# Transformer block with two token mixers and a convolutional gated feed-forward

A Trainium2 kernel in raw Bass, and a series of changes to it. Each change is traced through the code, then its result is given.

The weights arrive as a stream of units in four slots; the scalar engine rounds each unit into `w_hi`, the vector engine forms the remainder `w_lo`, and the tensor engine multiplies high and low parts in three matmuls per tile of 128 rows. `phase1_body` walks 22 units per head, two per projection tile, and between the units all three engines run the head's norms, scores, gates and recurrence, each in a fixed slot `p`. The engines are joined only by counting semaphores: `w_hi_ready` and `w_ready` pass the splits on, `unit_done` frees weight slots, and `tile_out` says that a bank has been emptied. Later phases merge the two mixers through gates, add the residual, and run a gated feed-forward with a short convolution. Many work buffers share addresses, so in this kernel a value is safe only while a semaphore wait holds back the next writer of its bytes.

## The inputs

The reference program's inputs, by name, type and shape:

~~~text
x: float32 [1, 512, 2048]
g_mix: float32 [1, 2048]
w_in: float32 [1, 2048, 11264]
g_q: float32 [1, 128]
g_k: float32 [1, 128]
lb_logits: float32 [2, 1024]
g_hg_out: float32 [1, 128]
p_a: float32 [1, 1024, 2048]
p_b: float32 [1, 1024, 2048]
w_o: float32 [1, 2048, 2048]
g_ffn: float32 [1, 2048]
w_up: float32 [1, 2048, 11264]
conv_w: float32 [1, 3, 11264]
conv_b: float32 [1, 11264]
w_down: float32 [1, 5632, 2048]
~~~

## The kernel

This version passes the check below. Parts that the changes do not touch are left out, as marked.

~~~python
import numpy as np
import concourse.bass as bass
from concourse import mybir
F32 = mybir.dt.float32
F32R = mybir.dt.float32r
I32 = mybir.dt.int32
ALU = mybir.AluOpType
ACT = mybir.ActivationFunctionType
P = 128
SEQ = 512
DM = 2048
KT = DM // P
HEADS = 8
FF = 5632
FT = FF // P
EPS = 1e-6
SCALE = float(P) ** -0.5
MASKED = -(2.0 ** 100)
UK = 8
UC = UK * P
WSLOTS = 4
LEAD = 3
NB = SEQ // P
LEVELS = 7
HEAD_UNITS = 22
HEAD_TILES = 11
HEADS_PER_BODY = 2
# ... lines 28 to 31 left out
GROUP = 4
GROUPS = FT // GROUP
UP_UNITS = 4 * GROUP
DOWN_UNITS = KT // 2
# ... lines 36 to 39 left out
GROUP_UNITS = UP_UNITS + DOWN_UNITS
UNITS = START4 + GROUPS * GROUP_UNITS
LAST_DOWN = UNITS - DOWN_UNITS
# ... lines 43 to 46 left out
GROUP_TILES = 2 * GROUP + KT
TILES_LAST = TILES_BODY4 + (GROUPS - 1) * GROUP_TILES
ROW = [0, 512, 896, 1152, 1280]
P_MIX, P_FFN, P_CONV = 0, KT, 2 * KT
P_LB0 = P_CONV + 2 * FT * 4
P_LB1 = P_LB0 + HEADS
P_GQ = P_LB1 + HEADS
P_GK, P_GH = P_GQ + 1, P_GQ + 2
NPAR = P_GQ + 3
DVE_STEPS1, ACT_STEPS1 = 110, 12
class Steps:
    def __init__(self, eng, sem):
        self.eng, self.sem, self.base, self.n = eng, sem, 0, 0
    def did(self, ins):
        ins.then_inc(self.sem, 1)
        self.n += 1
    def wait(self, back=0):
        self.eng.wait_ge(self.sem, self.base + (self.n - back))
def build_program(nc, x_t, wstream, params, out_t):
    gates_dram = nc.dram_tensor("gates_scratch", (KT, 2, P, SEQ), F32, kind="Internal").ap()
    h_dram = nc.dram_tensor("h_scratch", (P, KT * SEQ), F32, kind="Internal").ap()
    base = (nc.sbuf_base + 63) // 64 * 64
    T = SEQ * 4
    def sb(name, cols, at, dt=F32):
        return nc.alloc_sbuf_tensor_at(name, [P, cols], dt, offset=base + at)
# ... lines 72 to 94 left out
    NZ = ROW[4]
# ... lines 96 to 101 left out
    S = sb("S", NB * SEQ, at)
# ... lines 103 to 105 left out
    suf = sb("suf", SEQ, at + NB * T + 4 * 6 * P + 2 * T)
    assert at + NB * T + 4 * 6 * P + 3 * T <= R4
    tile = [R4 + j * T for j in range(12)]
    qn, kn, v_in, v_tok = (sb(n, SEQ, tile[j]) for j, n in enumerate(("qn", "kn", "v_in", "v_tok")))
    sq, ms, rs, tmp, r_tok, og = (sb(n, SEQ, tile[4 + j]) for j, n in
                                  enumerate(("sq", "ms", "rs", "tmp", "r_tok", "og")))
    g_out = [sb(f"g_out{j}", SEQ, tile[10 + j]) for j in range(2)]
    g_in = [sb(f"g_in{j}", 2 * SEQ, tile[2 * j]) for j in range(2)]
    xr = [sb(f"xr{j}", SEQ, tile[j]) for j in range(2)]
    hb = [sb(f"hb{j}", SEQ, tile[10 + j]) for j in range(2)]
    PAD = 2
    a_pad = [sb("a_gate", SEQ + PAD, tile[0]), sb("a_val", SEQ + PAD, tile[0] + T + 32)]
    y_gate, y_val = sb("y_gate", SEQ, tile[3]), sb("y_val", SEQ, tile[4])
# ... lines 119 to 123 left out
    gq_s = sb("gq_s", 1, c0)
    wait_cell = sb("wait_cell", 1, c0 + 32)
    c0 += 64
    ident = sb("ident", P, c0)
    ones = sb("ones", P, c0 + 4 * P)
    ntri_r = sb("ntri_r", P, c0 + 8 * P, F32R)
    nones_r = sb("nones_r", P, c0 + 12 * P, F32R)
    ident_r = sb("ident_r", P, c0 + 16 * P, F32R)
    nmask_r = sb("nmask_r", P, c0 + 20 * P, F32R)
    lmask = sb("lmask", LEVELS * 64, c0 + 24 * P)
    assert base + c0 + 24 * P + 4 * LEVELS * 64 <= nc.sbuf_usable_end
    ntri, nones, nmask = (sb(n, P, tile[j]) for j, n in enumerate(("ntri", "nones", "nmask")))
    bank = [nc.alloc_psum_tensor(f"bank{j}", [P, SEQ], F32) for j in range(8)]
    Z = bank[2:6]
    misc_a, misc_b = bank[6], bank[7]
    BANKS2, BANKS3 = [2, 3, 4, 5], [6, 7, 0, 1]
    BANKS4 = [2, 3, 4, 5, 6, 7, 0, 1]
    sem = nc.alloc_semaphore
    w_in_slot = [sem(f"w_in_slot{j}") for j in range(WSLOTS)]
    w_hi_ready, w_ready = sem("w_hi_ready"), sem("w_ready")
    unit_done = sem("unit_done")
    tile_out = sem("tile_out")
    par_in = sem("par_in")
    x_arrived = [sem(f"x_arrived{j}") for j in range(4)]
    const_step, const_ready = sem("const_step"), sem("const_ready")
    u_hi_ready, u_ready, x_sq_ready = sem("u_hi_ready"), sem("u_ready"), sem("x_sq_ready")
    sumsq_ready, rms_sum, rms_ms, rms_rs, rms_step = (
        sem(n) for n in ("sumsq_ready", "rms_sum", "rms_ms", "rms_rs", "rms_step"))
    lb_exp, lb_max = sem("lb_exp"), sem("lb_max")
    sq_ready, ssq_done, ms_ready, rs_ready = sem("sq_ready"), sem("ssq_done"), sem("ms_ready"), sem("rs_ready")
    qk_ready, vt_done, vt_ready = sem("qk_ready"), sem("vt_done"), sem("vt_ready")
    z_done, log1p_ready, sp_ready = sem("z_done"), sem("log1p_ready"), sem("sp_ready")
    sp_hi_ready, sp_lo_ready, c_done, prob_ready = (
        sem("sp_hi_ready"), sem("sp_lo_ready"), sem("c_done"), sem("prob_ready"))
    mix_done, sig_ready, silu_done = sem("mix_done"), sem("sig_ready"), sem("silu_done")
    xl_ready, lev_done, sel_ready, cross_ready = (
# ... lines 160 to 175 left out
    def cols(t, j, n=SEQ):
        return t[:, bass.ds(j * n, n)] if not isinstance(j, int) else t[:, j * n:(j + 1) * n]
    def col(t, j):
        return t[:, bass.ds(j, 1)] if not isinstance(j, int) else t[:, j:j + 1]
    def diagonal(m):
        a = S[:, 0:1]
        if m == 0:
            return bass.AP(tensor=a.tensor, offset=a.offset, ap=[list(a.ap[0]), [SEQ + P, NB], [1, P]])
        return bass.AP(tensor=a.tensor, offset=a.offset + m,
                       ap=[list(a.ap[0]), [SEQ + P, NB], [2 * m, 64 // m], [1, m]])
    def halves(t, m, c=SEQ):
        return t[:, 0:c].rearrange("p (g two r) -> p g two r", two=2, r=m)
    LEVEL_AT = {0: (0, 0), 1: (0, 256), 2: (1, 0), 3: (1, 256), 4: (0, 0), 5: (0, 256), 6: (1, 0)}
    ROUND = [(0, 1, 2, 3), (4, 5, 6)]
    with nc.Block() as block:
        @block.sync
        def _(sp_):
            def load_unit(n, slot):
                sp_.dma_start(w_raw[:, slot * UC:(slot + 1) * UC], wstream[n, :, :]
                              if isinstance(n, int) else wstream[bass.ds(n, 1), :, :]
                              .rearrange("o p c -> (o p) c")).then_inc(w_in_slot[slot], 16)
            XC = KT * SEQ // 4
            for c in range(4):
                sp_.dma_start(x_in[:, c * XC:(c + 1) * XC], x_t[:, c * XC:(c + 1) * XC]).then_inc(x_arrived[c], 16)
                load_unit(c, c)
            with sp_.Fori(1, UNITS // WSLOTS) as r:
                for slot in range(WSLOTS):
                    sp_.wait_ge(w_ready, r * WSLOTS + (slot + 1 - WSLOTS))
                    load_unit(r * WSLOTS + slot, slot)
            for d in range(DOWN_UNITS):
                sp_.wait_ge(tile_out, 2 + TILES_LAST + 2 * d + 2)
                sp_.dma_start(out_t[:, 2 * d * SEQ:(2 * d + 2) * SEQ],
                              h_acc[:, 2 * d * SEQ:(2 * d + 2) * SEQ]).then_inc(out_stored, 16)
            sp_.wait_ge(out_stored, 16 * DOWN_UNITS)
        @block.gpsimd
        def _(pool):
            pool.dma_start(par[:, :], params).then_inc(par_in, 16)
            n = 0
            def step(ins):
                nonlocal n
                ins.then_inc(const_step, 1)
                n += 1
                pool.wait_ge(const_step, n)
            step(pool.memset(ones[:, :], 1.0))
            step(pool.memset(nones[:, :], -1.0))
# ... lines 221 to 244 left out
            def load_gates(c, j):
                src = gates_dram[c, :, :, :] if isinstance(c, int) else \
                    gates_dram[bass.ds(c, 1), :, :, :].rearrange("o a p c -> (o a) p c")
                pool.dma_start(g_in[j][:, :].rearrange("p (a c) -> p a c", a=2),
                               src.rearrange("a p c -> p a c")).then_inc(gate_in[j], 16)
# ... lines 250 to 255 left out
            for j in range(2):
                pool.wait_ge(m_raw_ready, KT)
                pool.dma_start(xr[j][:, :], x_t[:, j * SEQ:(j + 1) * SEQ]).then_inc(xr_in[j], 16)
            with pool.Fori(0, KT // 2 - 1) as r:
                for j in range(2):
                    pool.wait_ge(tile_out, r * 2 + (2 + TILES3 + j + 1))
                    pool.dma_start(cols(h_dram, r * 2 + j), hb[j][:, :]).then_inc(h_stored[j], 16)
                    pool.dma_start(xr[j][:, :], cols(x_t, r * 2 + (j + 2))).then_inc(xr_in[j], 16)
            for j in range(2):
                c = KT - 2 + j
# ... lines 266 to 272 left out
        def _(act):
            steps = Steps(act, act_step)
            def split_hi(n, slot, arrived):
                act.wait_ge(w_in_slot[slot], arrived)
                act.wait_ge(unit_done, n + 1)
                act.activation(w_hi[:, slot * UC:(slot + 1) * UC], w_raw[:, slot * UC:(slot + 1) * UC],
                               ACT.Copy).then_inc(w_hi_ready, 1)
            def split_ahead(start, i, body, p):
                q = p + LEAD
                if isinstance(i, int):
                    n = start + i * body + q
                    if n < UNITS:
                        split_hi(n, n % WSLOTS, 16 * (n // WSLOTS + 1))
                else:
                    assert start % WSLOTS == 0 and body % WSLOTS == 0
                    split_hi(i * body + (start + q), q % WSLOTS,
                             i * (16 * body // WSLOTS) + 16 * ((start + q) // WSLOTS + 1))
            act.wait_ge(par_in, 16)
            XC = KT * SEQ // 4
            def squares(c):
                act.activation(x_sq[:, c * XC:(c + 1) * XC], x_in[:, c * XC:(c + 1) * XC],
                               ACT.Square).then_inc(x_sq_ready, 1)
            for c in range(4):
                act.wait_ge(x_arrived[c], 16)
                for k in range(4 * c, 4 * c + 4):
                    act.activation(cols(u_hi, k), cols(x_in, k), ACT.Copy,
                                   scale=col(par, P_MIX + k)).then_inc(u_hi_ready, 1)
                if c < LEAD:
                    split_hi(c, c, 16)
                if c > 0:
                    squares(c - 1)
            squares(3)
            act.wait_ge(lb_max, 2)
            act.activation(lb[:, 0:2 * HEADS], lb[:, 2 * HEADS:4 * HEADS], ACT.Exp).then_inc(lb_exp, 1)
            def inv_sqrt_start(ready, value, done):
                act.wait_ge(ready, value)
                steps.did(act.activation(rs[:, :], ms[:, :], ACT.Ln))
                steps.wait()
                act.activation(rs[:, :], rs[:, :], ACT.Exp, scale=-0.5).then_inc(done, 1)
            def phase1_body(i):
                for hh in range(HEADS_PER_BODY):
                    def per(a, b):
                        return i * (HEADS_PER_BODY * a) + (hh * a + b)
                    def tile_ready(t):
                        act.wait_ge(tile_out, per(HEAD_TILES, 2 + t + 1))
                    for p in range(HEAD_UNITS):
                        split_ahead(0, i, BODY1, hh * HEAD_UNITS + p)
                        if p == 1:
                            if isinstance(i, int) and hh == 0:
                                inv_sqrt_start(rms_ms, 1, rms_rs)
                            tile_ready(0)
                            act.activation(sq[:, :], qn[:, :], ACT.Square).then_inc(sq_ready, 1)
                        if p == 3:
                            inv_sqrt_start(ms_ready, per(3, 1), rs_ready)
                            tile_ready(1)
                            act.activation(sq[:, :], kn[:, :], ACT.Square).then_inc(sq_ready, 1)
                        if p == 4:
                            inv_sqrt_start(ms_ready, per(3, 2), rs_ready)
                        if p == 6:
                            act.wait_ge(vt_done, per(2, 1))
                            act.activation(v_tok[:, :], misc_b[:, :], ACT.Copy).then_inc(vt_ready, 1)
                            act.wait_ge(z_done, per(1, 1))
                            for b in range(NB):
                                ins = act.activation(za[:, ROW[b]:ROW[b + 1]], Z[b][:, b * P:SEQ], ACT.Abs)
                            steps.did(ins)
                            steps.wait()
                            steps.did(act.activation(za[:, :], za[:, :], ACT.Exp, scale=-1.0))
                            steps.wait()
                            act.activation(za[:, :], za[:, :], ACT.Ln, bias=1.0).then_inc(log1p_ready, 1)
                        if p == 7:
                            act.wait_ge(sp_ready, per(1, 1))
                            act.activation(sp_hi[:, :], sp[:, :], ACT.Copy).then_inc(sp_hi_ready, 1)
                        if p == 9:
                            act.wait_ge(c_done, per(1, 1))
# ... lines 347 to 351 left out
                            tile_ready(4)
                            act.activation(rs[:, :], qn[:, :], ACT.Sigmoid).then_inc(sig_ready, 1)
                        if p == 10:
                            act.wait_ge(mix_done, per(2, 1))
                            act.activation(cols(y_raw, per(1, 0)), misc_a[:, :], ACT.Copy).then_inc(act_step, 1)
                            steps.n += 1
                        if p == 12:
                            act.wait_ge(vt_done, per(2, 2))
                            act.activation(v_tok[:, :], misc_b[:, :], ACT.Copy).then_inc(vt_ready, 1)
                        if p == 13:
                            tile_ready(6)
                            act.wait_ge(silu_done, per(2, 1))
                            act.activation(rs[:, :], og[:, :], ACT.Sigmoid).then_inc(sig_ready, 1)
                        if p == 15:
                            act.wait_ge(lev_done, per(2, 2))
                            act.activation(S[:, P:SEQ], Z[2][:, 0:3 * P], ACT.Copy)
                            act.activation(S[:, SEQ + 2 * P:2 * SEQ], Z[3][:, 0:2 * P], ACT.Copy)
                            act.activation(S[:, 2 * SEQ + 3 * P:3 * SEQ], Z[3][:, 2 * P:3 * P],
                                           ACT.Copy).then_inc(cross_ready, 1)
                        if p == 17:
                            act.wait_ge(mix_done, per(2, 2))
                            act.activation(cols(y_raw, per(1, HEADS)), misc_b[:, :], ACT.Copy)
                            act.activation(sq[:, :], misc_b[:, :], ACT.Square).then_inc(sq_ready, 1)
                        if p == 18:
                            inv_sqrt_start(ms_ready, per(3, 3), rs_ready)
            phase1_body(0)
            assert steps.n - 1 == ACT_STEPS1, steps.n
            with act.Fori(1, HEADS // HEADS_PER_BODY) as i:
                steps.base, steps.n = i * ACT_STEPS1, 1
# ... lines 381 to 383 left out
            YC = GROUP * SEQ
            for c in range(4):
                if c == 2:
                    act.wait_ge(yb_ready, HEADS)
                if c == 0:
                    steps.wait()
                act.activation(y_hi[:, c * YC:(c + 1) * YC], y_raw[:, c * YC:(c + 1) * YC],
                               ACT.Copy).then_inc(y_hi_ready, 1)
            with act.Fori(0, KT // 2) as i:
                for c in range(2):
                    for p in range(2):
# ... lines 395 to 398 left out
                        if p == 1:
                            act.wait_ge(m_raw_ready, i * 2 + (c + 1))
                            act.activation(cols(m_hi, i * 2 + c), cols(m_raw, i * 2 + c),
                                           ACT.Copy).then_inc(m_hi_ready, 1)
            with act.Fori(0, KT // 2) as i:
                for c in range(2):
                    for p in range(2):
                        split_ahead(START3, i, 2 * 2, 2 * c + p)
                        if p == 1:
# ... lines 408 to 410 left out
                            act.wait_ge(v_ready, i * 2 + (c + 1))
                            act.activation(sq[:, :], hb[c][:, :], ACT.Square).then_inc(h_sq_ready, 1)
            def conv_term(q, t_out, which, conv_col):
                act.wait_ge(tile_out, t_out)
                y = (y_gate, y_val)[which]
                act.activation(y[:, :], a_pad[which][:, PAD:PAD + SEQ], ACT.Identity,
                               scale=col(par, conv_col + 2), bias=col(par, conv_col + 3)).then_inc(conv_start, 1)
            def up_slot(p, par_g, q0, t0):
# ... lines 419 to 426 left out
                if r == 0 and f > 0:
                    k = par_g * GROUP + f - 1
                    act.wait_ge(s_raw_ready, q0 + f)
                    act.activation(cols(s_hi, k), cols(s_raw, k), ACT.Copy).then_inc(s_hi_ready, 1)
            for p in range(UP_UNITS):
                split_ahead(START4, 0, UP_UNITS, p)
# ... lines 433 to 446 left out
        def _(dve):
            steps = Steps(dve, dve_step)
            def split_lo(n, slot):
                dve.wait_ge(w_hi_ready, n + 1)
                dve.tensor_tensor(w_lo[:, slot * UC:(slot + 1) * UC], w_raw[:, slot * UC:(slot + 1) * UC],
                                  w_hi[:, slot * UC:(slot + 1) * UC].bitcast(F32), ALU.subtract).then_inc(w_ready, 1)
            def split_ahead(start, i, body, p):
                q = p + LEAD
                if isinstance(i, int):
                    n = start + i * body + q
                    if n < UNITS:
                        split_lo(n, n % WSLOTS)
                else:
                    split_lo(i * body + (start + q), q % WSLOTS)
# ... lines 461 to 463 left out
            steps.did(dve.tensor_tensor(lb[:, 0:HEADS], par[:, P_LB0:P_LB0 + HEADS],
                                        par[:, P_LB1:P_LB1 + HEADS], ALU.max))
            steps.wait()
            for j, at_ in enumerate((P_LB0, P_LB1)):
                dve.tensor_tensor(lb[:, (2 + j) * HEADS:(3 + j) * HEADS], par[:, at_:at_ + HEADS],
                                  lb[:, 0:HEADS], ALU.subtract).then_inc(lb_max, 1)
            XC = KT * SEQ // 4
            for c in range(4):
                if c == 3:
                    dve.wait_ge(x_sq_ready, 2)
                    steps.did(dve.tensor_tensor(x_sq[:, 0:XC], x_sq[:, 0:XC], x_sq[:, XC:2 * XC], ALU.add))
                for k in range(4 * c, 4 * c + 4):
                    dve.wait_ge(u_hi_ready, k + 1)
                    dve.scalar_tensor_tensor(out=cols(u_lo, k), in0=cols(x_in, k), scalar=col(par, P_MIX + k),
                                             in1=cols(u_hi, k).bitcast(F32), op0=ALU.mult,
                                             op1=ALU.subtract).then_inc(u_ready, 1)
                if c < LEAD:
                    split_lo(c, c)
            steps.wait()
            dve.wait_ge(x_sq_ready, 4)
            steps.did(dve.tensor_tensor(x_sq[:, 0:XC], x_sq[:, 0:XC], x_sq[:, 2 * XC:3 * XC], ALU.add))
            steps.wait()
            steps.did(dve.tensor_tensor(x_sq[:, 0:XC], x_sq[:, 0:XC], x_sq[:, 3 * XC:4 * XC], ALU.add))
            steps.wait()
            steps.did(dve.tensor_tensor(x_sq[:, 0:XC // 2], x_sq[:, 0:XC // 2], x_sq[:, XC // 2:XC], ALU.add))
            steps.wait()
            dve.tensor_tensor(sq[:, :], x_sq[:, 0:SEQ], x_sq[:, SEQ:2 * SEQ], ALU.add).then_inc(sumsq_ready, 1)
            dve.wait_ge(const_ready, 1)
            dve.tensor_copy(ident_r[:, :], ident[:, :])
            dve.tensor_copy(ntri_r[:, :], ntri[:, :])
            dve.tensor_copy(nones_r[:, :], nones[:, :])
            steps.did(dve.tensor_copy(nmask_r[:, :], nmask[:, :]))
            dve.wait_ge(lb_exp, 1)
            steps.did(dve.tensor_tensor(lb[:, 2 * HEADS:3 * HEADS], lb[:, 0:HEADS], lb[:, HEADS:2 * HEADS], ALU.add))
            steps.wait()
            steps.did(dve.reciprocal(lb[:, 3 * HEADS:4 * HEADS], lb[:, 2 * HEADS:3 * HEADS]))
            steps.wait()
            steps.did(dve.tensor_tensor(lb[:, 0:HEADS], lb[:, 0:HEADS], lb[:, 3 * HEADS:4 * HEADS], ALU.mult))
            steps.wait()
            steps.did(dve.tensor_scalar(lb[:, HEADS:2 * HEADS], lb[:, 0:HEADS], -1.0, 1.0, ALU.mult, ALU.add))
            STEPS0 = steps.n
            def mean_square(psum, width, done):
                dve.tensor_scalar(ms[:, :], psum[:, :], 1.0 / width, EPS, ALU.mult, ALU.add).then_inc(done, 1)
            def newton(st, out):
                st.did(dve.tensor_tensor(tmp[:, :], rs[:, :], rs[:, :], ALU.mult))
                st.wait()
                st.did(dve.tensor_tensor(tmp[:, :], tmp[:, :], ms[:, :], ALU.mult))
                st.wait()
                st.did(dve.tensor_scalar(tmp[:, :], tmp[:, :], -0.5, 1.5, ALU.mult, ALU.add))
                st.wait()
                st.did(dve.tensor_tensor(out, tmp[:, :], rs[:, :], ALU.mult))
                st.wait()
            rms_steps = Steps(dve, rms_step)
            def token_factor(k, psum):
                dve.wait_ge(rms_sum, k)
                mean_square(psum, DM, rms_ms)
                dve.wait_ge(rms_rs, k)
                newton(rms_steps, r_tok[:, :])
            def level(L):
                m = 1 << L
                X = halves(xl[:, L * SEQ:(L + 1) * SEQ], m)
                F_, G_ = halves(pre, m), halves(suf, m)
                Q, K = halves(qn, m), halves(kn, m)
# ... lines 527 to 534 left out
                steps.did(dve.tensor_tensor(X[:, :, 1, :], Q[:, :, 1, :], F_[:, :, 1, :], ALU.mult))
                steps.wait(1)
                steps.did(dve.tensor_tensor(F_[:, :, 1, :], F_[:, :, 1, :],
                                            F_[:, :, 0, m - 1:m].broadcast_to((P, g, m)), ALU.mult))
                steps.wait()
            def select(rnd):
                for L in ROUND[rnd]:
                    m, g = 1 << L, 64 >> L
                    zb, at_ = LEVEL_AT[L]
                    mask = lmask[:, L * 64:(L + 1) * 64].rearrange("p (j r) -> p j r", j=g) \
                        .bitcast(I32).unsqueeze(1).broadcast_to((P, NB, g, m))
                    data = Z[zb][:, at_:at_ + 256].rearrange("p (b j r) -> p b j r", b=NB, j=g)
                    ins = dve.copy_predicated(diagonal(m), mask, data)
                    if rnd == 0 or L != ROUND[rnd][-1]:
                        steps.did(ins)
                        steps.wait()
                        dve.memset(wait_cell[:, :], 0.0)
                if rnd == 0:
                    mask = ident[:, :].bitcast(I32).unsqueeze(1).broadcast_to((P, NB, P))
                    ins = dve.copy_predicated(diagonal(0), mask,
                                              Z[2][:, :].rearrange("p (b t) -> p b t", b=NB))
                ins.then_inc(sel_ready, 1)
            def phase1_body(i):
                for hh in range(HEADS_PER_BODY):
                    def per(a, b):
                        return i * (HEADS_PER_BODY * a) + (hh * a + b)
                    def take(t, out):
                        dve.wait_ge(unit_done, per(HEAD_UNITS, WSLOTS + 2 * t + 2))
                        dve.tensor_tensor(out, bank[(hh * HEAD_TILES + t) % 2][:, :], r_tok[:, :],
                                          ALU.mult).then_inc(tile_out, 1)
                    def normed(k, x, gain):
                        dve.wait_ge(rs_ready, per(3, k))
                        newton(steps, tmp[:, :])
                        return dve.scalar_tensor_tensor(out=x, in0=x, scalar=gain, in1=tmp[:, :],
                                                        op0=ALU.mult, op1=ALU.mult)
                    def gate_out(t):
                        j = (t - 7) % 2
                        stores = per(32, 16 * ((t - 7) // 2))
                        if not isinstance(stores, int) or stores:
                            dve.wait_ge(gate_stored[j], stores)
                        take(t, g_out[j][:, :])
                    for p in range(HEAD_UNITS):
                        split_ahead(0, i, BODY1, hh * HEAD_UNITS + p)
                        if p == 1:
                            if isinstance(i, int) and hh == 0:
                                token_factor(1, misc_b)
                            take(0, qn[:, :])
                        if p == 3:
                            take(1, kn[:, :])
                        if p == 4:
                            normed(1, qn[:, :], gq_s[:, :]).then_inc(qk_ready, 1)
                        if p in (3, 4, 18):
                            k = {3: 1, 4: 2, 18: 3}[p]
                            dve.wait_ge(ssq_done, per(3, k))
                            mean_square(misc_a, P, ms_ready)
                        if p == 5:
                            normed(2, kn[:, :], col(par, P_GK)).then_inc(qk_ready, 1)
                            take(2, v_in[:, :])
                        if p == 7:
                            take(3, pre[:, :])
                            dve.wait_ge(log1p_ready, per(1, 1))
                            for b in range(NB):
                                ins = dve.scalar_tensor_tensor(out=sp[:, ROW[b]:ROW[b + 1]], in0=Z[b][:, b * P:SEQ],
                                                               scalar=0.0, in1=za[:, ROW[b]:ROW[b + 1]],
                                                               op0=ALU.max, op1=ALU.add)
                            ins.then_inc(sp_ready, 1)
                        if p == 8:
                            dve.wait_ge(sp_hi_ready, per(1, 1))
                            dve.tensor_tensor(sp_lo[:, :], sp[:, :], sp_hi[:, :].bitcast(F32),
                                              ALU.subtract).then_inc(sp_lo_ready, 1)
                        if p == 9:
                            take(4, qn[:, :])
                            dve.memset(suf[:, :], 1.0)
                        if p == 10:
# ... lines 609 to 611 left out
                            dve.wait_ge(sig_ready, per(3, 2))
                            dve.tensor_tensor(qn[:, :], qn[:, :], rs[:, :], ALU.mult).then_inc(silu_done, 1)
                            steps.wait()
                            steps.did(dve.tensor_scalar(kn[:, :], pre[:, :], -1.0, 1.0, ALU.mult, ALU.add))
                            steps.wait()
                            dve.wait_ge(silu_done, per(2, 1))
                        if p == 11:
# ... lines 619 to 629 left out
                        if p == 14:
# ... lines 631 to 639 left out
                            steps.did(dve.tensor_tensor(kc[:, 0:3 * P], kn[:, 0:3 * P], suf[:, 0:3 * P], ALU.mult))
                            steps.wait(2)
                            steps.did(dve.tensor_scalar(cq[:, 4 * P:5 * P], cq[:, 5 * P:6 * P],
                                                        pre[:, 3 * P - 1:3 * P], None, ALU.mult))
                            steps.did(dve.tensor_scalar(cq[:, P:2 * P], cq[:, 3 * P:4 * P],
                                                        pre[:, 2 * P - 1:2 * P], None, ALU.mult))
                            steps.wait()
                            dve.tensor_scalar(cq[:, 2 * P:3 * P], cq[:, 4 * P:5 * P],
                                              pre[:, 2 * P - 1:2 * P], None, ALU.mult).then_inc(xl_ready, 1)
                        if p == 16:
                            dve.wait_ge(lev_done, per(2, 2))
                            gate_out(7)
                            select(1)
                        if p == 17:
                            gate_out(8)
                        if p == 19:
                            yb = cols(y_raw, per(1, HEADS))
                            steps.did(normed(3, yb, col(par, P_GH)))
                            steps.wait()
                            dve.wait_ge(silu_done, per(2, 2))
                            dve.tensor_tensor(yb, yb, og[:, :], ALU.mult).then_inc(yb_ready, 1)
                            gate_out(9)
# ... lines 662 to 670 left out
            YC = GROUP * SEQ
            for c in range(4):
# ... lines 673 to 675 left out
                dve.tensor_tensor(y_lo[:, c * YC:(c + 1) * YC], y_raw[:, c * YC:(c + 1) * YC],
                                  y_hi[:, c * YC:(c + 1) * YC].bitcast(F32), ALU.subtract).then_inc(y_ready, 1)
            step2 = steps.n
            with dve.Fori(0, KT // 2) as i:
                for c in range(2):
                    for p in range(2):
# ... lines 682 to 688 left out
                        if p == 1:
# ... lines 690 to 694 left out
                            dve.tensor_tensor(cols(m_lo, i * 2 + c), mr, cols(m_hi, i * 2 + c).bitcast(F32),
                                              ALU.subtract).then_inc(m_ready, 1)
            steps.did(dve.memset(og[:, :], 0.0))
            steps.wait()
            acc0 = steps.n
            def phase3_body(i):
# ... lines 701 to 729 left out
            def take_up(unit, t_bank, which):
                dve.wait_ge(unit_done, unit)
                dve.tensor_tensor(a_pad[which][:, PAD:PAD + SEQ], bank[BANKS4[t_bank]][:, :], r_tok[:, :],
                                  ALU.mult).then_inc(tile_out, 1)
            def conv_rest(which, conv_col, started, out_wait):
                y = (y_gate, y_val)[which]
                dve.wait_ge(conv_start, started)
                dve.wait_ge(tile_out, out_wait)
                steps.did(dve.scalar_tensor_tensor(out=y[:, :], in0=a_pad[which][:, PAD - 1:PAD - 1 + SEQ],
                                                   scalar=col(par, conv_col + 1), in1=y[:, :],
                                                   op0=ALU.mult, op1=ALU.add))
                steps.wait()
                return dve.scalar_tensor_tensor(out=y[:, :], in0=a_pad[which][:, 0:SEQ],
                                                scalar=col(par, conv_col), in1=y[:, :],
                                                op0=ALU.mult, op1=ALU.add)
            def up_slot(p, par_g, q0, t0, u0, tb):
# ... lines 746 to 761 left out
                if r == 0 and f > 0:
                    k = par_g * GROUP + f - 1
                    steps.did(conv_rest(1, (q0 + f - 1) * 4 + (P_CONV + 4 * FT), q0 * 2 + 2 * f,
                                        t0 + (2 + 2 * f)))
                    steps.wait()
                    dve.wait_ge(silu_ready, q0 + f)
                    dve.tensor_tensor(cols(s_raw, k), y_gate[:, :], y_val[:, :], ALU.mult).then_inc(s_raw_ready, 1)
            def lo_part(k):
                dve.tensor_tensor(cols(s_lo, k), cols(s_raw, k), cols(s_hi, k).bitcast(F32),
                                  ALU.subtract).then_inc(s_ready, 1)
            def take_down(d, unit, tb):
                dve.wait_ge(unit_done, unit)
                for o in range(2):
                    c = 2 * d + o
                    dve.tensor_tensor(cols(h_acc, c), bank[BANKS4[(tb + c) % 8]][:, :], cols(h_acc, c),
                                      ALU.add).then_inc(tile_out, 1)
# ... lines 778 to 802 left out
        def _(pe):
            pe.sem_inc(unit_done, WSLOTS)
            def three(out, slot, kk, hi, lo, first, last):
                wh = w_hi[:, slot * UC + kk * P:slot * UC + (kk + 1) * P]
                wl = w_lo[:, slot * UC + kk * P:slot * UC + (kk + 1) * P]
                nc.tensor.matmul(out, wh, hi, start=first, stop=False)
                nc.tensor.matmul(out, wh, lo, start=False, stop=False)
                return nc.tensor.matmul(out, wl, hi, start=False, stop=last)
            def unit(n, slot, b, hi, lo, k0, first, last, ready=None, step=None):
                pe.wait_ge(w_ready, n + 1)
                for kk in range(UK):
                    if ready is not None and kk % step == 0:
                        pe.wait_ge(ready, (k0 + kk) // step + 1)
                    ins = three(bank[b][:, :], slot, kk, cols(hi, k0 + kk), cols(lo, k0 + kk),
                                first and kk == 0, last and kk == UK - 1)
                ins.then_inc(unit_done, 1)
            def sum_squares(out, x):
                return nc.tensor.matmul(out[:, :], ones[:, :], x, start=True, stop=True)
            def to_tokens():
                for b in range(NB):
                    ins = nc.tensor.transpose(misc_b[:, b * P:(b + 1) * P], v_in[:, b * P:(b + 1) * P], ident[:, :])
                ins.then_inc(vt_done, 1)
            def mix(out):
                for b in range(NB):
                    ins = nc.tensor.matmul(out[:, b * P:SEQ], v_tok[:, b * P:(b + 1) * P],
                                           S[:, b * SEQ + b * P:(b + 1) * SEQ], start=b == 0, stop=b == NB - 1,
                                           skip_group_check=True)
                ins.then_inc(mix_done, 1)
            def levels(rnd):
                for L in ROUND[rnd]:
                    m = 1 << L
                    zb, at_ = LEVEL_AT[L]
                    for b in range(NB):
                        blk = xl[:, L * SEQ + b * P:L * SEQ + (b + 1) * P]
                        right = halves(blk, m, P)[:, :, 1, :]
                        dst = Z[zb][:, at_ + b * 64:at_ + (b + 1) * 64].rearrange("p (j r) -> p j r", r=m)
                        ins = nc.tensor.matmul(dst, blk, right, start=True, stop=True)
                return ins
            def phase1_body(i):
                for hh in range(HEADS_PER_BODY):
                    def per(a, b):
                        return i * (HEADS_PER_BODY * a) + (hh * a + b)
                    for p in range(HEAD_UNITS):
                        t, half = divmod(p, 2)
                        if half == 0:
                            pe.wait_ge(tile_out, per(HEAD_TILES, t + 1))
                        unit(per(HEAD_UNITS, p), (hh * HEAD_UNITS + p) % WSLOTS, (hh * HEAD_TILES + t) % 2,
                             u_hi, u_lo, UK * half, half == 0, half == 1,
                             u_ready if isinstance(i, int) and hh == 0 and p < 2 else None, 1)
                        if p == 1 and isinstance(i, int) and hh == 0:
                            pe.wait_ge(const_step, 1)
                            pe.wait_ge(sumsq_ready, 1)
                            sum_squares(misc_b, sq[:, :]).then_inc(rms_sum, 1)
                        if p in (3, 4, 18):
                            pe.wait_ge(sq_ready, per(3, {3: 1, 4: 2, 18: 3}[p]))
                            sum_squares(misc_a, sq[:, :]).then_inc(ssq_done, 1)
                        if p == 6:
                            if isinstance(i, int) and hh == 0:
                                pe.wait_ge(const_ready, 1)
                            pe.wait_ge(tile_out, per(HEAD_TILES, 2 + 2 + 1))
                            to_tokens()
                            pe.wait_ge(qk_ready, per(2, 2))
                            for b in range(NB):
                                nc.tensor.matmul(Z[b][:, b * P:SEQ], kn[:, b * P:(b + 1) * P], qn[:, b * P:SEQ],
# ... lines 867 to 922 left out
            def up(n0, t0, tb, sum_h=False):
                for t in range(2 * GROUP):
                    pe.wait_ge(tile_out, t0 + (t + 3 - 8))
                    for half in range(2):
                        p = 2 * t + half
                        unit(n0 + p, p % WSLOTS, BANKS4[(tb + t) % 8], v_hi, v_lo, UK * half, half == 0, half == 1,
                             v_ready if sum_h and t == 0 else None, 1)
                    if sum_h and t == 0:
                        pe.wait_ge(sumsq_ready, 2)
                        sum_squares(bank[1], tmp[:, :]).then_inc(rms_sum, 1)
            def down(n0, t0, tb, parity, s_wait):
                pe.wait_ge(s_ready, s_wait)
                for d in range(DOWN_UNITS):
                    pe.wait_ge(w_ready, n0 + (d + 1))
                    for o in range(2):
                        t = 2 * d + o
                        pe.wait_ge(tile_out, t0 + (t + 3 - 8))
                        for kk in range(GROUP):
                            k = parity * GROUP + kk
                            ins = three(bank[BANKS4[(tb + t) % 8]][:, :], d % WSLOTS, o * GROUP + kk,
                                        cols(s_hi, k), cols(s_lo, k), kk == 0, kk == GROUP - 1)
                    ins.then_inc(unit_done, 1)
# ... lines 945 to 953 left out
def column_tiles(w):
    k, n = w.shape
    return w.reshape(k // UC, UK, P, n // P, P).transpose(3, 0, 2, 1, 4).reshape(n // P, k // UC, P, UC)
def weight_stream(w_in, p_a, p_b, w_o, w_up, w_down):
    s = np.empty((UNITS, P, UC), np.float32)
    wi = column_tiles(w_in)
    H = HEADS
# ... lines 961 to 979 left out
def channels(a):
    return a.reshape(-1, P).T
def kernel(x, g_mix, w_in, g_q, g_k, lb_logits, g_hg_out, p_a, p_b, w_o, g_ffn, w_up, conv_w, conv_b, w_down):
# ... lines 983 to 997 left out
    args = [nc.dram_tensor(n, a.shape, F32, kind="ExternalInput").ap() for n, a in arrays.items()]
    out = nc.dram_tensor("out_t", (P, KT * SEQ), F32, kind="ExternalOutput").ap()
# ... lines 1000 to 1003 left out
~~~

## The check

Each version is built for the chip and then run in the instruction-level simulator with its race detector on. The run must end, and the outputs must be finite and agree with the reference within bounds. A version can fail by a data race (a PSUM bank conflict among them), a semaphore race, a deadlock, NaN or inf, wrong values, a read of memory that it has not written, or a refusal by the build. The simulator fills memory that was never written with NaN and refuses most reads of bytes that still belong to an earlier tile.

## Change 1, to the kernel above

~~~diff
--- before.py
+++ after.py
@@ -144,7 +144,7 @@
     unit_done = sem("unit_done")
     tile_out = sem("tile_out")
     par_in = sem("par_in")
-    x_arrived = [sem(f"x_arrived{j}") for j in range(4)]
+    x_arrived = [sem(f"x_arrived{j}") for j in range(8)]
     const_step, const_ready = sem("const_step"), sem("const_ready")
     u_hi_ready, u_ready, x_sq_ready = sem("u_hi_ready"), sem("u_ready"), sem("x_sq_ready")
     sumsq_ready, rms_sum, rms_ms, rms_rs, rms_step = (
@@ -194,10 +194,11 @@
                 sp_.dma_start(w_raw[:, slot * UC:(slot + 1) * UC], wstream[n, :, :]
                               if isinstance(n, int) else wstream[bass.ds(n, 1), :, :]
                               .rearrange("o p c -> (o p) c")).then_inc(w_in_slot[slot], 16)
-            XC = KT * SEQ // 4
+            XC = KT * SEQ // 8
             for c in range(4):
-                sp_.dma_start(x_in[:, c * XC:(c + 1) * XC], x_t[:, c * XC:(c + 1) * XC]).then_inc(x_arrived[c], 16)
                 load_unit(c, c)
+                for e in (2 * c, 2 * c + 1):
+                    sp_.dma_start(x_in[:, e * XC:(e + 1) * XC], x_t[:, e * XC:(e + 1) * XC]).then_inc(x_arrived[e], 16)
             with sp_.Fori(1, UNITS // WSLOTS) as r:
                 for slot in range(WSLOTS):
                     sp_.wait_ge(w_ready, r * WSLOTS + (slot + 1 - WSLOTS))
@@ -292,13 +293,15 @@
             def squares(c):
                 act.activation(x_sq[:, c * XC:(c + 1) * XC], x_in[:, c * XC:(c + 1) * XC],
                                ACT.Square).then_inc(x_sq_ready, 1)
+            split_hi(0, 0, 16)
             for c in range(4):
-                act.wait_ge(x_arrived[c], 16)
                 for k in range(4 * c, 4 * c + 4):
+                    if k % 2 == 0:
+                        act.wait_ge(x_arrived[k // 2], 16)
                     act.activation(cols(u_hi, k), cols(x_in, k), ACT.Copy,
                                    scale=col(par, P_MIX + k)).then_inc(u_hi_ready, 1)
-                if c < LEAD:
-                    split_hi(c, c, 16)
+                if c < LEAD - 1:
+                    split_hi(c + 1, c + 1, 16)
                 if c > 0:
                     squares(c - 1)
             squares(3)
@@ -315,15 +318,17 @@
                         return i * (HEADS_PER_BODY * a) + (hh * a + b)
                     def tile_ready(t):
                         act.wait_ge(tile_out, per(HEAD_TILES, 2 + t + 1))
+                    late = int(isinstance(i, int) and hh == 0)
                     for p in range(HEAD_UNITS):
                         split_ahead(0, i, BODY1, hh * HEAD_UNITS + p)
-                        if p == 1:
-                            if isinstance(i, int) and hh == 0:
+                        if p == 1 + late:
+                            if late:
                                 inv_sqrt_start(rms_ms, 1, rms_rs)
                             tile_ready(0)
                             act.activation(sq[:, :], qn[:, :], ACT.Square).then_inc(sq_ready, 1)
+                        if p == 2 + late:
+                            inv_sqrt_start(ms_ready, per(3, 1), rs_ready)
                         if p == 3:
-                            inv_sqrt_start(ms_ready, per(3, 1), rs_ready)
                             tile_ready(1)
                             act.activation(sq[:, :], kn[:, :], ACT.Square).then_inc(sq_ready, 1)
                         if p == 4:
@@ -468,6 +473,7 @@
                 dve.tensor_tensor(lb[:, (2 + j) * HEADS:(3 + j) * HEADS], par[:, at_:at_ + HEADS],
                                   lb[:, 0:HEADS], ALU.subtract).then_inc(lb_max, 1)
             XC = KT * SEQ // 4
+            split_lo(0, 0)
             for c in range(4):
                 if c == 3:
                     dve.wait_ge(x_sq_ready, 2)
@@ -477,8 +483,8 @@
                     dve.scalar_tensor_tensor(out=cols(u_lo, k), in0=cols(x_in, k), scalar=col(par, P_MIX + k),
                                              in1=cols(u_hi, k).bitcast(F32), op0=ALU.mult,
                                              op1=ALU.subtract).then_inc(u_ready, 1)
-                if c < LEAD:
-                    split_lo(c, c)
+                if c < LEAD - 1:
+                    split_lo(c + 1, c + 1)
             steps.wait()
             dve.wait_ge(x_sq_ready, 4)
             steps.did(dve.tensor_tensor(x_sq[:, 0:XC], x_sq[:, 0:XC], x_sq[:, 2 * XC:3 * XC], ALU.add))
@@ -573,23 +579,24 @@
                         if not isinstance(stores, int) or stores:
                             dve.wait_ge(gate_stored[j], stores)
                         take(t, g_out[j][:, :])
+                    late = int(isinstance(i, int) and hh == 0)
                     for p in range(HEAD_UNITS):
                         split_ahead(0, i, BODY1, hh * HEAD_UNITS + p)
-                        if p == 1:
-                            if isinstance(i, int) and hh == 0:
+                        if p == 1 + late:
+                            if late:
                                 token_factor(1, misc_b)
                             take(0, qn[:, :])
                         if p == 3:
                             take(1, kn[:, :])
-                        if p == 4:
+                        if p == 3 + late:
                             normed(1, qn[:, :], gq_s[:, :]).then_inc(qk_ready, 1)
-                        if p in (3, 4, 18):
-                            k = {3: 1, 4: 2, 18: 3}[p]
+                        if p in (2 + late, 4, 18):
+                            k = {2 + late: 1, 4: 2, 18: 3}[p]
                             dve.wait_ge(ssq_done, per(3, k))
                             mean_square(misc_a, P, ms_ready)
                         if p == 5:
+                            take(2, v_in[:, :])
                             normed(2, kn[:, :], col(par, P_GK)).then_inc(qk_ready, 1)
-                            take(2, v_in[:, :])
                         if p == 7:
                             take(3, pre[:, :])
                             dve.wait_ge(log1p_ready, per(1, 1))
@@ -850,7 +857,7 @@
                              u_hi, u_lo, UK * half, half == 0, half == 1,
                              u_ready if isinstance(i, int) and hh == 0 and p < 2 else None, 1)
                         if p == 1 and isinstance(i, int) and hh == 0:
-                            pe.wait_ge(const_step, 1)
+                            pe.wait_ge(const_step, 2)
                             pe.wait_ge(sumsq_ready, 1)
                             sum_squares(misc_b, sq[:, :]).then_inc(rms_sum, 1)
                         if p in (3, 4, 18):
~~~

The x load is cut into eighths queued behind the weight units, the first split moves ahead, and the early norm steps of phase1_body change slots. Two things are to be checked: whether the vector engine's wait for ssq_done at p == 2 can be met by a sum issued at p == 3, and whether ms and rs keep their values until each newton has read them.

Outside the first head `late` is 0, and the vector engine awaits `ssq_done` at p == 2 with the head's units 0 to 5 already split. The sum at p == 3 needs units 0 to 3 and the head's first `sq_ready`. That comes from the scalar `Square` of `qn` at p == 1, after `take(0)`, which needs units 0 and 1. In p == 2 the scalar engine splits unit 5 before it waits for `ms_ready`. In the first head wait and sum both stand at p == 3, and the `rms_ms` wait follows the split of unit 5. The wait can be met.

The second `mean_square` rewrites `ms` at p == 4. `normed(1)` precedes it, at p == 3 or higher up in p == 4. It waits for `rs_ready`, so the scalar `Ln` has read `ms`, and `newton` waits after each step. `rs` is next rewritten after `ms_ready` `per(3, 2)`, which that `mean_square` raises. After `normed(2)` at p == 5, the `Sigmoid` into `rs` waits for `tile_ready(4)`, whose `take` comes at p == 9. The `newton` in `token_factor` and the one in `normed(3)` likewise end before the next `mean_square` on the vector queue. Both buffers keep their values.

Verdict: it passes the check.

Result: the version passed the check.

## Change 2, on top of change 1

~~~diff
--- before.py
+++ after.py
@@ -150,7 +150,7 @@
     sumsq_ready, rms_sum, rms_ms, rms_rs, rms_step = (
         sem(n) for n in ("sumsq_ready", "rms_sum", "rms_ms", "rms_rs", "rms_step"))
     lb_exp, lb_max = sem("lb_exp"), sem("lb_max")
-    sq_ready, ssq_done, ms_ready, rs_ready = sem("sq_ready"), sem("ssq_done"), sem("ms_ready"), sem("rs_ready")
+    sq_hi_ready, sq_ready, ssq_done, ms_ready, rs_ready = sem("sq_hi_ready"), sem("sq_ready"), sem("ssq_done"), sem("ms_ready"), sem("rs_ready")
     qk_ready, vt_done, vt_ready = sem("qk_ready"), sem("vt_done"), sem("vt_ready")
     z_done, log1p_ready, sp_ready = sem("z_done"), sem("log1p_ready"), sem("sp_ready")
     sp_hi_ready, sp_lo_ready, c_done, prob_ready = (
@@ -312,6 +312,10 @@
                 steps.did(act.activation(rs[:, :], ms[:, :], ACT.Ln))
                 steps.wait()
                 act.activation(rs[:, :], rs[:, :], ACT.Exp, scale=-0.5).then_inc(done, 1)
+            def squares_of(x, hi):
+                steps.did(act.activation(sq[:, :], x, ACT.Square))
+                steps.wait()
+                act.activation(hi[:, :], sq[:, :], ACT.Copy).then_inc(sq_hi_ready, 1)
             def phase1_body(i):
                 for hh in range(HEADS_PER_BODY):
                     def per(a, b):
@@ -849,6 +853,7 @@
                 for hh in range(HEADS_PER_BODY):
                     def per(a, b):
                         return i * (HEADS_PER_BODY * a) + (hh * a + b)
+                    late = int(isinstance(i, int) and hh == 0)
                     for p in range(HEAD_UNITS):
                         t, half = divmod(p, 2)
                         if half == 0:
@@ -856,15 +861,15 @@
                         unit(per(HEAD_UNITS, p), (hh * HEAD_UNITS + p) % WSLOTS, (hh * HEAD_TILES + t) % 2,
                              u_hi, u_lo, UK * half, half == 0, half == 1,
                              u_ready if isinstance(i, int) and hh == 0 and p < 2 else None, 1)
-                        if p == 1 and isinstance(i, int) and hh == 0:
-                            pe.wait_ge(const_step, 2)
+                        if p == 2 and late:
+                            pe.wait_ge(const_step, 1)
                             pe.wait_ge(sumsq_ready, 1)
                             sum_squares(misc_b, sq[:, :]).then_inc(rms_sum, 1)
-                        if p in (3, 4, 18):
-                            pe.wait_ge(sq_ready, per(3, {3: 1, 4: 2, 18: 3}[p]))
+                        if p in (2 + late, 4, 18):
+                            pe.wait_ge(sq_ready, per(3, {2 + late: 1, 4: 2, 18: 3}[p]))
                             sum_squares(misc_a, sq[:, :]).then_inc(ssq_done, 1)
                         if p == 6:
-                            if isinstance(i, int) and hh == 0:
+                            if late:
                                 pe.wait_ge(const_ready, 1)
                             pe.wait_ge(tile_out, per(HEAD_TILES, 2 + 2 + 1))
                             to_tokens()
~~~

The tensor engine issues the rms sum and the first sum of squares at other slots, with a lower const_step count, and sq_hi_ready and squares_of are added without callers. Two things are to be checked: whether the sq_ready count awaited at p == 2 can be reached from units already issued, and whether sq still holds the x sums when sum_squares(misc_b, sq) reads it.

Outside the first head the sum now follows unit 2 and awaits `sq_ready` `per(3, 1)`. The scalar engine raises it with the `Square` of `qn` at p == 1, behind its split of unit 4, which needs unit 0 done, and behind `tile_ready(0)`. `take(0)` at vector p == 1 needs units 0 and 1 and the same split of unit 4. Units 0, 1 and 2 all stand ahead of the wait on the tensor engine, so the count is reached. In the first head that sum stays at p == 3. The rms sum follows unit 2, whose `w_ready` 3 is met before `phase1_body`.

The vector engine writes the x sums into `sq` and raises `sumsq_ready`, which the tensor engine awaits. `ones` is the first memset, so `const_step` 1 covers the other operand. The next writer of `sq` is the scalar `Square` at p == 2, behind `rms_ms` 1. `token_factor` raises `rms_ms` only after `rms_sum` 1, and the matmul itself raises `rms_sum`. The x sums are read before they are replaced.

Verdict: it passes the check.

Result: the version passed the check.

## Change 3, on top of change 1

~~~diff
--- before.py
+++ after.py
@@ -588,10 +588,10 @@
                             take(0, qn[:, :])
                         if p == 3:
                             take(1, kn[:, :])
-                        if p == 3 + late:
+                        if p == 4:
                             normed(1, qn[:, :], gq_s[:, :]).then_inc(qk_ready, 1)
-                        if p in (2 + late, 4, 18):
-                            k = {2 + late: 1, 4: 2, 18: 3}[p]
+                        if p in (3, 4, 18):
+                            k = {3: 1, 4: 2, 18: 3}[p]
                             dve.wait_ge(ssq_done, per(3, k))
                             mean_square(misc_a, P, ms_ready)
                         if p == 5:
~~~

On the vector engine, normed(1) returns to slot p == 4 and the first mean_square to p == 3 in every head, while the scalar engine keeps its slots. Two things are to be checked: whether ms is read by normed(1) before the second mean_square overwrites it, and whether the scalar engine's wait for ms_ready at p == 2 + late precedes no split_hi that this mean_square depends on.

At p == 4 the block with `normed(1, qn[:, :], gq_s[:, :])` is printed above the block with `mean_square`, and `newton` waits after each of its steps. The second `mean_square` therefore writes `ms` after the reads of `normed(1)`. That place holds.

The scalar engine waits for the first `ms_ready` at p == 2 + late. In the first head that is p == 3, after the split of unit 6, which is what the vector engine needs at p == 3. In the second head `late` is 0. The scalar engine splits unit 22 + 5 = 27 at p == 2, bringing `w_hi_ready` to 28, and then waits for `ms_ready` `per(3, 1)` = 4. The `mean_square` that raises `ms_ready` to 4 now stands at vector p == 3, behind `split_lo` of unit 28, which awaits `w_hi_ready` 29. Number 29 is the scalar split at p == 3, behind the `ms_ready` wait.

Each engine waits for the other. The tensor engine issues the first sum, then halts at p == 4 on `sq_ready` 5, whose `Square` of `kn` is also scalar p == 3. The circle is closed.

Verdict: it deadlocks.

Result: the version deadlocked.

~~~text
DeadlockException: Deadlock detected!
simulate(): machine quiescent with 55 timeline(s) still parked — deadlock:
  core 0 I-2246: parked on SemWait { wait: SyncWait { sync_type: semaphore, id: 104, ant_name: Some("w_hi_ready"), wait_mode: sem_ge_imm, wait_value: Some(29), wait_reg: None }, receive_overhead_ns: 7 }
  core 0 I-2248: parked on DeviceAcquire { device: Engine { engine: DVE, component: WAIT_STAGE }, role: OTHER, parts: DeviceParts { mask: 65535, mode: 0 } }
  core 0 I-2250: parked on DeviceAcquire { device: Engine { engine: DVE, component: WAIT_STAGE }, role: OTHER, parts: DeviceParts { mask: 65535, mode: 0 } }
  core 0 I-2252: parked on DeviceAcquire { device: Engine { engine: DVE, component: WAIT_STAGE }, role: OTHER, parts: DeviceParts { mask: 65535, mode: 0 } }
[cut]
~~~
